# A change to a kernel

A Trainium2 kernel in Tile. Each change is traced through the code before it is run; then its result is given, and at the end why.

## The inputs

From the reference program:

~~~python
D_MODEL = 1024
BATCH = 1
SEQ = 256
DEPTH = 2
HEAD_DIM = 64
DIL_GROUPS = ((128, 1), (512, 4), (2048, 16))
HEADS_PER_DIL_GROUP = 4
N_HEADS_A = HEADS_PER_DIL_GROUP * len(DIL_GROUPS)
N_HEADS_B = 6
N_HEADS_C = 6
N_HEADS = N_HEADS_A + N_HEADS_B + N_HEADS_C
MIX_WIDTH = N_HEADS * HEAD_DIM
WIDTH_A = HEADS_PER_DIL_GROUP * HEAD_DIM
WIDTH_B = N_HEADS_B * HEAD_DIM
WIDTH_C = N_HEADS_C * HEAD_DIM
ROPE_DIM = HEAD_DIM // 4
ROPE_THETA = 500000.0
MOBA_BLOCK = 256
MOBA_TOPK = 3
MOBA_QCHUNK = 32
SB_QBLOCK = 128
D_FF = 4 * D_MODEL
N_BRANCHES = 3
NORM_EPS = 1e-6
IN_COLS = 3 * MIX_WIDTH + N_BRANCHES * D_MODEL
GRID_W = 64
CTX_LEN = 256
MIX_WIDTH_2 = D_MODEL
GROUP_WIDTH = MIX_WIDTH_2 // 2
N_Q_HEADS = GROUP_WIDTH // HEAD_DIM
N_KV_HEADS = N_Q_HEADS // 4
KV_WIDTH = N_KV_HEADS * HEAD_DIM
HYENA_WIDTH = GROUP_WIDTH
HYENA_ORDER = 2
HYENA_SHORT_CONV = 3
HYENA_EMB = 33
HYENA_HIDDEN = 64
HYENA_DECAY_TARGET = 1e-2
HYENA_SHORT_DECAY_PCT = 0.3
Q_BLOCK = 128
def setup_inputs(seed=0):
    out = dict(first_inputs(seed))
    for name, value in second_inputs(seed + 1).items():
        if name != "x":
            out[name + "_2"] = value
    return out
def setup_inputs(seed=0):
    import zlib
    import numpy as np
    out = dict(_drawn_inputs(seed))
    spreads = {}
    factors = {'glob_q_norm_2': 8.0,
     'glob_k_norm_2': 8.0,
     'hy_conv_b_2': 2.932,
     'win_q_norm_2': 8.0,
     'win_k_norm_2': 8.0,
     'win_sink_2': 8.0,
     'nat_q_norm_2': 8.0,
     'nat_k_norm_2': 8.0,
     'nat_rpb_2': 36.111}
    for name, (base, spread) in spreads.items():
        noise = np.random.default_rng([zlib.crc32(name.encode()), seed]).standard_normal(out[name].shape)
        drawn = base * np.exp(spread * noise) if base else spread * noise
        out[name] = jnp.asarray(drawn.astype(out[name].dtype))
    for name, factor in factors.items():
        out[name] = (out[name] * factor).astype(out[name].dtype)
    return out
~~~

## The kernel

This version passes the check below. Parts that the changes do not touch are left out, as marked.

~~~python
import math
from contextlib import ExitStack
import numpy as np
import concourse.bass as bass
import concourse.tile as tile
from concourse import mybir
F32 = mybir.dt.float32
F32R = mybir.dt.float32r
AF = mybir.ActivationFunctionType
ALU = mybir.AluOpType
PSUM = bass.MemoryType.PSUM
P = 128
T = 256
D = 1024
NCH = D // P
EPS = 1e-6
NEG = -1e30
def _rope1():
    inv = np.exp(np.float32(-math.log(500000.0)) * np.arange(0, 16, 2, dtype=np.float32) / np.float32(16)).astype(np.float32)
    ang = np.arange(T, dtype=np.float32)[:, None] * inv[None, :]
    cos, sin = np.cos(ang).T.astype(np.float32), np.sin(ang).T.astype(np.float32)
    c, s = np.ones((P, T), np.float32), np.zeros((P, T), np.float32)
    for h in (0, 64):
        c[h:h + 8], c[h + 8:h + 16] = cos, cos
        s[h:h + 8], s[h + 8:h + 16] = -sin, sin
    return c, s
# ... lines 27 to 31 left out
    add = lambda m: np.where(m, 0.0, NEG).astype(np.float32)
# ... lines 33 to 39 left out
    tri = -(kk[:, None] >= kk[None, :]).astype(np.float32)
# ... lines 41 to 51 left out
MAGIC = 12582912.0
SIN = [(-1.0) ** i / math.factorial(2 * i + 1) for i in range(10)]
TWO_PI = (6.28125, 0.0019353071795864769)
HYPOS = 33
SHUF8 = [i ^ 8 if i < 16 else i for i in range(32)]
QK_A = [("q", 0), ("q", 1), ("q", 2), ("q", 3), ("q", 4), ("q", 5), ("k", 0), ("k", 1), ("k", 2), ("k", 3), ("k", 4), ("k", 5)]
QK_B = [("q", 6), ("q", 7), ("k", 6), ("k", 7), ("q", 8), ("k", 8)]
QK_C = [("q", 9), ("q", 10), ("k", 9), ("k", 10), ("q", 11), ("k", 11)]
QK_ORDER = QK_A + QK_B + QK_C
GATE_ORDER = [b * 8 + 2 * i + j for i in range(4) for b in range(3) for j in range(2)]
HYPOS = 33
PERM = np.concatenate([np.arange(64) + 64 * h for p in range(4) for h in (p, p + 4)])
# ... lines 64 to 92 left out
    ft = np.concatenate([np.cos(th * t * 2 * j), np.cos(th * t * (2 * j + 1)), np.sin(th * t * 2 * j), np.sin(th * t * (2 * j + 1))], 1)
    ft[:, 256] = 0.0
    nyq = np.stack([np.cos(math.pi * t[:, 0]), 0 * t[:, 0]], 1)
    sh = t + 0.5
# ... lines 97 to 110 left out
def _fm_tiles(w):
    k, f = w.shape
    return w.reshape(k // P, P, f // P, P).transpose(2, 1, 0, 3).reshape(f // P, P, k)
def _tm_tiles(w, n):
    f = w.shape[1]
    return w.reshape(4, 2, P, f // n, n).transpose(3, 0, 2, 1, 4).reshape(4 * (f // n), P, 2 * n)
def _layout(inputs):
# ... lines 118 to 124 left out
        cols = np.concatenate([np.arange(P) + (0 if t == "q" else 1536) + P * i for t, i in QK_ORDER])
        qk.append(_fm_tiles(w[:, cols]))
        vv.append(_tm_tiles(w[:, 3072:4608], 384))
        cols = np.concatenate([np.arange(P) + 4608 + P * i for i in GATE_ORDER])
# ... lines 129 to 139 left out
    at = lambda names, sizes: dict(zip(names, np.cumsum((0,) + sizes)))
    off = at(("aq", "ak", "av", "hu", "ag", "hg"), (512, 128, 128, 1536, 512, 512))
    r = lambda t, n, p=False: off[t] + (PERM if p else np.arange(n))
    cols = np.concatenate([r("hu", 1536), r("ak", 256), r("aq", 512, True), r("ag", 512, True), r("hg", 512)])
    out["w2e"] = _fm_tiles(w[0][:, cols])
    off = at(("wq", "wk", "wv", "nq", "nk", "nv", "wg", "ng"), (512, 128, 128, 512, 512, 512, 512, 512))
    cols = np.concatenate([r("wk", 256), r("nk", 512), r("wq", 512, True), r("nq", 512), r("wg", 512, True), r("ng", 512)])
# ... lines 147 to 150 left out
    ada = a["w_ada_2"].reshape(2, NCH, P, 3072)
# ... lines 152 to 154 left out
    pair = lambda v: np.concatenate([v, v])[:, None]
# ... lines 156 to 172 left out
    ci = np.clip(cl[None, :] - cl[:, None] + 15, 0, 30)
    bias = np.where(ok[None], a["nat_rpb_2"][0][:, ri, ci], np.float32(NEG))
    out["rpb"] = bias.reshape(8, 2, P, T).transpose(0, 2, 1, 3).reshape(8, P, 2 * T)
    out.update(_C2)
    return {k: np.ascontiguousarray(v, dtype=np.float32) for k, v in out.items()}
class _K:
    NU = 52
    def __init__(self, tc, ctx, ins):
        self.tc, self.nc, self.ins = tc, tc.nc, ins
        pool = lambda n, **kw: ctx.enter_context(tc.tile_pool(name=n, bufs=1, **kw))
        self.res, self.wp, self.up, self.tp = pool("res"), pool("w"), pool("u"), pool("t")
        self.ps = pool("ps", space=PSUM)
    def psum(self, tag="mm"):
        return self.ps.tile([P, 512], F32, name="ps_" + tag, tag=tag, bufs={"mm": 3, "s": 3, "t": 1, "o": 1}[tag])
    def u(self, name, dtype=F32, shape=(P, 512)):
        return self.up.tile(list(shape), dtype, name=name, tag="u", bufs=self.NU)
    def pair(self, name):
        t = self.u(name, F32R)
        return t[:, :T], t[:, T:]
    def t2(self, name, dtype=F32, tag="q"):
        return self.tp.tile([P, 512], dtype, name=name, tag="t2" + tag, bufs={"a": 6, "q": 5, "h": 5}[tag])
    def t1(self, name, cols=T, tag="q"):
        if cols != T:
            return self.tp.tile([P, cols], F32, name=name, tag=f"t{cols}", bufs=24)
        return self.tp.tile([P, T], F32, name=name, tag="t1" + tag, bufs={"a": 2, "q": 6}[tag])
    def tmp(self, name, cols):
        return self.t1(name) if cols == T else self.t2(name)
    def load(self, src, name="c"):
        t = self.u(name)
        t = t[:src.shape[0], :src.shape[1]]
        self.nc.sync.dma_start(t, src)
        return t
    def table(self, after=()):
        ins = self.nc.scalar.preload_act_table_set("natural_log_exp_and_others")
        for i in after:
            self.tc.add_manual_dep(ins.ins, i.ins.name, mybir.DependencyInfo(mybir.DependencyClass.NoSync, mybir.DependencyReason.DATA),
                                   reason="behind the sigmoids")
    def split(self, hi, lo, v):
        self.nc.scalar.copy(hi, v)
        self.nc.vector.tensor_sub(lo, v, hi)
    def raw(self, src, n=1024):
        t = self.wp.tile([P, 1024], F32, name="raw", tag="raw", bufs=5)
        self.nc.sync.dma_start(t[:, :n], src)
        return t[:, :n]
    def weights(self, src, n=1024):
        raw = self.raw(src, n)
        hi = self.wp.tile([P, 1024], F32R, name="hi", tag="hi", bufs=3)
        lo = self.wp.tile([P, 1024], F32R, name="lo", tag="lo", bufs=3)
        self.split(hi[:, :n], lo[:, :n], raw)
        return hi, lo
    def mm3(self, out, w, x, start, stop):
        mm = self.nc.tensor.matmul
        (wh, wl), (xh, xl) = w, x
        mm(out, wh, xh, start=start, stop=False)
        mm(out, wh, xl, start=False, stop=False)
        mm(out, wl, xh, start=False, stop=stop)
    def fm(self, out, w, at, acts, start=True, stop=True):
        hi, lo = w
        n = len(acts)
        for c in range(n):
            s = slice((at + c) * P, (at + c + 1) * P)
            self.mm3(out, (hi[:, s], lo[:, s]), acts[c], start and c == 0, stop and c == n - 1)
    def tm(self, srcs, n, hs, emit):
        acc = {(i, t): self.psum("s" if i else "mm") for i in range(len(hs)) for t in range(2)}
        for c2, src in enumerate(srcs):
            hi, lo = self.weights(src, 2 * n)
            for (i, t), p in acc.items():
                s = slice(t * P, (t + 1) * P)
                for c in (2 * c2, 2 * c2 + 1):
                    cs = slice((c % 2) * n, (c % 2 + 1) * n)
                    xh, xl = hs[i][c]
                    self.mm3(p[:, :n], (xh[:, s], xl[:, s]), (hi[:, cs], lo[:, cs]), c == 0, c == NCH - 1)
        for (i, t), p in acc.items():
            emit(i, t, p[:, :n])
    def rsqrt(self, r, v, t):
        nc = self.nc
        nc.vector.tensor_scalar(t, v, EPS, None, op0=ALU.add)
        nc.scalar.activation(r, t, AF.Ln)
        nc.scalar.activation(r, r, AF.Exp, scale=-0.5)
        nc.vector.tensor_mul(t, t, r)
        nc.vector.scalar_tensor_tensor(t, t, -0.5, r, op0=ALU.mult, op1=ALU.mult)
        nc.vector.scalar_tensor_tensor(r, t, 1.5, r, op0=ALU.add, op1=ALU.mult)
    def square(self, acc, x, first):
        nc = self.nc
        if first:
            nc.scalar.activation(acc, x, AF.Square)
        else:
            sq = self.t1("sq")
            nc.scalar.activation(sq, x, AF.Square)
            nc.gpsimd.tensor_add(acc, acc, sq)
    def acc(self):
        return self.tp.tile([P, T], F32, name="acc", tag="acc", bufs=2)
    def rstd(self, acc):
        p = self.psum()
        self.nc.tensor.matmul(p[:, :T], self.mean, acc, start=True, stop=True)
        r = self.tp.tile([P, T], F32, name="rstd", tag="rstd", bufs=3)
        self.rsqrt(r, p[:, :T], self.t1("nt"))
        return r
    def sigmoids(self, pairs):
        nc = self.nc
        with self.tc.issue_after(self.last_exp.ins):
            done = [nc.scalar.activation(out, x, AF.Sigmoid) for out, x in pairs]
        self.table(done)
    def exp(self, *args, **kw):
        self.last_exp = self.nc.scalar.activation(*args, **kw)
    def exp_rows(self, sb, mn, scale, src=None):
        ls = self.t1("ls", 1)
        self.exp(sb, sb if src is None else src, AF.Exp, scale=scale, bias=mn, accum_out=ls)
        return ls
def _bc(ap, n):
    return ap[:, None, :].to_broadcast([P, n, ap.shape[-1]])
def _v3(t):
    return t.rearrange("p (a b) -> p a b", b=T)
def _half(half):
    return slice(half * 64, half * 64 + 64)
def block1(k, x, layers=(0, 1), fill=None):
    nc, ins = k.nc, k.ins
    g1 = k.res.tile([P, 40], F32, name="g1")
    nc.scalar.dma_start(g1, ins["g1"])
    acc = k.acc()
    for c in range(NCH):
        k.square(acc, x[c], c == 0)
    def gx(c, gi):
        g = g1[:, gi * 8 + c:gi * 8 + c + 1]
        hi, lo = k.pair("h")
        nc.scalar.activation(hi, x[c], AF.Copy, scale=g)
        nc.vector.scalar_tensor_tensor(lo, x[c], g, hi, op0=ALU.mult, op1=ALU.subtract)
        return hi, lo
    h = [gx(c, 2 * layers[0]) for c in range(NCH)]
    ct = [k.load(ins["c1"][:, 256 + 512 * i:768 + 512 * i], "c1") for i in range(5)]
    ropec, ropes = ct[0][:, :T], ct[0][:, T:]
    maska = (ct[1][:, :384], (ct[2], ct[3][:, :T]))
    maskb = (ct[1][:, 384:], (ct[3][:, T:],))
    maskc, tri = ct[4][:, :384], ct[4][:, 384:]
    for l in layers:
        rstd = rtok = None
        qkt, vt, oT = {}, {}, []
        def rstd_tok():
            p = k.psum()
            for t in range(2):
                nc.tensor.matmul(p[:, 2 * t:2 * t + 2], acc[:, t * P:(t + 1) * P], k.mean[:, :2], start=True, stop=True)
            r = k.t1("rtok", 4)
            k.rsqrt(r, p[:, :4], k.t1("ntok", 4))
            return r
        def qk_block(b, rope):
            nonlocal rstd, rtok
            p = k.psum()
            for f in range(2):
# ... lines 321 to 335 left out
        def v_group(n):
            def emit(i, t, p):
                v = k.u("v")[:, :384]
                nc.scalar.activation(v, p, AF.Copy, scale=rtok[:, 2 * t:2 * t + 1])
                vt[n, t] = v
            k.tm([ins["wv"][l, 4 * n + i] for i in range(4)], 384, [h], emit)
        def pv(o, head, half, pT, start, stop):
            n, off = divmod(head, 6)
            w = lambda t: vt[n, t][:, off * 64:off * 64 + 64]
            nc.tensor.matmul(o[_half(half), :T], w(0), pT[:, :T], start=start, stop=False)
            nc.tensor.matmul(o[_half(half), P:T], w(1), pT[:, T:T + P], start=False, stop=stop)
        def softmax_head(o, half, hs, masks):
            ps, ng = _half(half), len(hs)
            prob = []
# ... lines 350 to 382 left out
        def stick_head(o, half, hd):
# ... lines 384 to 395 left out
            nc.tensor.matmul(lp[:, :T], tri, e[:, :T], start=True, stop=False)
            nc.tensor.matmul(lp[:, P:T], k.neg1, e[:, T:T + P], start=False, stop=True)
            nc.tensor.matmul(lp[:, T:T + P], tri, e[:, T:T + P], start=True, stop=True)
            nc.vector.tensor_add(a, lp[:, :384], z)
            k.exp(a, a, AF.Exp)
            pv(o, hd, half, a, True, True)
        def head_pair(fn):
            o = k.psum("o")
            for half in range(2):
                fn(o, half)
            hi, lo = k.pair("oT")
            k.split(hi, lo, o[:, :T])
            oT.append((hi, lo))
        for b in range(6):
            qk_block(b, True)
        v_group(0)
        v_group(1)
        for p in range(2):
            head_pair(lambda o, half: softmax_head(o, half, [g * 4 + 2 * p + half for g in range(3)], maska))
        for b in range(6, 9):
            qk_block(b, True)
# ... lines 417 to 450 left out
        acc = k.acc()
# ... lines 452 to 458 left out
        for hf in range(2):
            u = []
            for b in range(8 * hf, 8 * hf + 8):
# ... lines 462 to 464 left out
                if rs2 is None:
                    rs2 = k.rstd(acc)
                    nc.vector.tensor_mul(rs2, rs2, rs2)
                    acc = k.acc()
                if fill:
                    fill(l, 1)
                r, uh, ul = k.t2("r"), k.u("uh", F32R), k.u("ul", F32R)
                nc.scalar.activation(r, p, AF.Relu)
                nc.vector.tensor_mul(r, r, r)
                k.split(uh, ul, r)
                for f in range(2):
                    s = slice(f * T, (f + 1) * T)
                    u.append((uh[:, s], ul[:, s]))
            if hf:
                h = []
                if fill:
                    fill(l, 2)
            for c in range(NCH):
                p = k.psum()
                for q in range(2):
                    k.fm(p[:, :T], k.weights(ins["wd"][l, 2 * hf + q, c]), 0, u[8 * q:8 * q + 8], q == 0, q == 1)
                t = k.t1("dn")
                nc.vector.tensor_mul(t, p[:, :T], rs2)
                nc.vector.tensor_add(x[c], x[c], t)
                if fill:
                    fill(l, 1)
                if hf:
                    if l != layers[-1]:
                        h.append(gx(c, 2 * l + 2))
                    k.square(acc, x[c], c == 0)
    rf = k.rstd(acc)
    for c in range(NCH):
        nc.vector.scalar_tensor_tensor(x[c], x[c], g1[:, 32 + c:33 + c], rf, op0=ALU.mult, op1=ALU.mult)
def ada(k):
    nc, ins, g2 = k.nc, k.ins, k.g2
    sc = k.res.tile([P, NCH, 2], F32, name="sc")
    e = k.res.tile([P, NCH, 2], F32, name="sce")
    b = k.res.tile([P, 2, 24], F32, name="bada")
    out = k.res.tile([P, 2, 24, 2], F32, name="adaT")
    nc.sync.dma_start(sc, ins["cond"])
    nc.sync.dma_start(b, ins["bada"])
    yield [(e, sc)]
    nc.vector.tensor_mul(sc, sc, e)
    groups = [[(l, s) for s in range(4)] for l in range(2)] + [[(l, s) for l in range(2) for s in (4, 5)]]
    for i, group in enumerate(groups):
        ps = k.psum("o")
        for c in range(NCH):
            raws = [k.raw(ins["wada"][i, c, :, 1024 * n:1024 * n + 1024]) for n in range(2)]
            for g in range(4):
                nc.tensor.matmul(ps[32 * g:32 * g + 2, :], sc[:, c, :], raws[g // 2][:, 512 * (g % 2):512 * (g % 2) + 512],
                                 start=c == 0, stop=c == NCH - 1)
            yield
        rows = k.t2("rows")
        nc.gpsimd.memset(rows, 0.0)
        tp = k.psum("o")
        for g in range(4):
            r = slice(32 * g, 32 * g + 2)
            nc.scalar.copy(rows[r, :], ps[r, :])
        for j in range(4):
            nc.tensor.transpose(tp[:, j * P:(j + 1) * P], rows[:, j * P:(j + 1) * P], k.ident)
        tv = tp.rearrange("p (a b) -> p a b", b=P)
        for g, (l, s) in enumerate(group):
            nc.vector.tensor_tensor(out[:, l, 4 * s:4 * s + 4, :], tv[:, :, 32 * g:32 * g + 2],
                                    b[:, l, 4 * s:4 * s + 4, None].to_broadcast([P, 4, 2]), op=ALU.add)
    for l in range(2):
        v = out[:, l, 8:16, :]
        nc.vector.tensor_scalar(v, v, 1.0, None, op0=ALU.add)
        nc.vector.tensor_tensor(v, v, g2[:, 8 * l:8 * l + 8, None].to_broadcast([P, 8, 2]), op=ALU.mult)
    k.ada = out
def hyena_spectra(k):
    nc, ins = k.nc, k.ins
    hz = k.load(ins["hz"], "hz")
    hm = k.load(ins["hm"], "hm")
    h = hz
    for i in range(2):
        ps = k.psum("s")
        nc.tensor.matmul(ps[:64, :T], hm[:HYPOS, :64] if i == 0 else hm[:, 64:128], h, start=True, stop=True)
        a = k.u("ha")[:64, :T]
        n = k.t1("hn")[:64]
# ... lines 544 to 546 left out
        for part in TWO_PI:
            nc.vector.scalar_tensor_tensor(a, n, -part, a, op0=ALU.mult, op1=ALU.add)
        t, p = k.t1("ht")[:64], k.u("hp")[:64, :T]
        nc.vector.tensor_mul(t, a, a)
        nc.vector.tensor_scalar(p, t, SIN[-1], SIN[-2], op0=ALU.mult, op1=ALU.add)
        for cf in SIN[-3::-1]:
            nc.vector.tensor_mul(p, p, t)
            nc.vector.tensor_scalar(p, p, cf, None, op0=ALU.add)
        nc.vector.tensor_mul(p, p, a)
        h = p
    ft = []
    for t in range(2):
        raw = k.raw(ins["hft"][:, 512 * t:512 * t + 512], 512)
        hi, lo = k.u("fth", F32R), k.u("ftl", F32R)
        k.split(hi, lo, raw)
        ft.append((hi, lo))
    ny = k.res.tile([P, 4], F32, name="ny")
    nyr = k.res.tile([P, 4], F32R, name="nyr")
    nc.sync.dma_start(ny, ins["hny"])
    nc.scalar.copy(nyr, ny)
    dec = [k.load(ins["dec"][:, 512 * i:512 * i + 512], "dec") for i in range(3)]
    spec = []
    for o in range(2):
        w3 = [k.load(ins["hw3"][:, 512 * (2 * o + d):512 * (2 * o + d) + 512], "w3") for d in range(2)]
        skip = k.load(ins["skip"][:, 512 * o:512 * o + 512], "skip")
        f = {}
        sq = k.t2("fsq", tag="h")
        for t in range(2):
            for d in range(2):
                ps = k.psum("s")
                nc.tensor.matmul(ps, h[:, t * P:(t + 1) * P], w3[d], start=True, stop=True)
                f[d, t] = k.u("f")
                nc.vector.tensor_mul(f[d, t], ps, dec[2 if (d, t) == (1, 0) else t])
                if (d, t) == (0, 0):
                    nc.scalar.activation(sq, f[d, t], AF.Square)
                else:
                    s2 = k.t2("fs2", tag="h")
                    nc.scalar.activation(s2, f[d, t], AF.Square)
                    nc.gpsimd.tensor_add(sq, sq, s2)
        ps = k.psum("s")
        nc.tensor.matmul(ps, k.ones, sq, start=True, stop=True)
        r = k.u("fr")
        k.rsqrt(r, ps, k.t2("fn", tag="h"))
        eo = {}
        for t in range(2):
            for i, op in enumerate((ALU.add, ALU.subtract)):
                v = k.t2("fv", tag="h")
                hi, lo = k.u("fh", F32R), k.u("fl", F32R)
                nc.vector.tensor_tensor(v, f[0, t], f[1, t], op=op)
                k.split(hi, lo, v)
                eo[i, t] = (hi, lo)
        sp = {}
        for m, name in enumerate(("Ae", "Ao", "Be", "Bo")):
            ps = k.psum("s")
            for t in range(2):
                s = slice(P * m, P * m + P)
                k.mm3(ps, (ft[t][0][:, s], ft[t][1][:, s]), eo[m // 2, t], t == 0, t == 1)
            sp[name] = k.u(name)
            nc.vector.tensor_mul(sp[name], ps, r)
            if m < 2:
                nc.gpsimd.tensor_add(sp[name], sp[name], skip)
        sp["Ny"] = k.u("Ny")
        nc.gpsimd.tensor_copy(sp["Ny"], sp["Ae"])
        ps = k.psum("s")
        for t in range(2):
            for i in range(2):
                nc.tensor.matmul(ps[:2, :], nyr[:, 2 * t:2 * t + 2], eo[0, t][i], start=t + i == 0, stop=t + i == 2)
        nc.vector.tensor_mul(sp["Ny"][:1], ps[:1, :], r[:1])
        nc.vector.tensor_add(sp["Ny"][:1], sp["Ny"][:1], skip[:1])
        spec.append(sp)
    return spec
def block2(k, x, adaT, spec):
    nc, ins, g2 = k.nc, k.ins, k.g2
    adc = lambda l, which, c, j: adaT[:, l, 8 * which + c, j:j + 1]
    gcol = {n: 16 + i for i, n in enumerate(("gq", "gk", "wq", "wk", "nq", "nk"))}
    sink, cwo = 22, 30
    g8 = k.res.tile([P, 22], F32, name="g8")
    nc.vector.tensor_scalar(g8, g2[:, :22], 0.125, None, op0=ALU.mult)
    nsink = k.res.tile([P, 8], F32, name="nsink")
    nc.vector.tensor_scalar(nsink, g2[:, sink:sink + 8], -1.0, None, op0=ALU.mult)
    rope2 = k.load(ins["rope2"], "rope2")
    rc, rs = rope2[:, :T], rope2[:, T:]
    def context():
        cx = []
        for c in range(0, NCH, 2):
            t = k.u("cx")
            nc.sync.dma_start(_v3(t), ins["ctx"][:, c:c + 2])
            cx += [t[:, :T], t[:, T:]]
        return cx
    def modnorm(xs, l, j):
        acc = k.acc()
        for c in range(NCH):
            k.square(acc, xs[c], c == 0)
        r = k.rstd(acc)
        h = []
        for c in range(NCH):
            t = k.t1("mt")
            nc.vector.scalar_tensor_tensor(t, xs[c], adc(l, 1, c, j), r, op0=ALU.mult, op1=ALU.mult)
            hi, lo = k.pair("h")
            sh = adc(l, 0, c, j)
            nc.scalar.activation(hi, t, AF.Identity, bias=sh)
            nc.vector.scalar_tensor_tensor(lo, t, sh, hi, op0=ALU.add, op1=ALU.subtract)
            h.append((hi, lo))
        return h
    def proj(src, b, hs):
        ws = [k.weights(src[2 * b + f]) for f in range(2)]
        out = []
        for h in hs:
            p = k.psum()
            for f in range(2):
                k.fm(p[:, f * T:(f + 1) * T], ws[f], 0, h)
            out.append(p)
        return out
    def qknorm(p, n, g, rope, eighth, out):
# ... lines 661 to 670 left out
        sh = k.tmp("qsh", n)
# ... lines 672 to 676 left out
    def silu_in(p):
        out = k.u("sg")
        nc.vector.tensor_copy(out, p)
        return out
    def silus(ps):
        es = [k.t2("se") for _ in ps]
        k.sigmoids(list(zip(es, ps)))
        for e, p in zip(es, ps):
            nc.vector.tensor_mul(p, p, e)
        return [p[:, i * T:(i + 1) * T] for p in ps for i in range(2)]
    def values(p):
        vf, out = k.t1("vf"), k.u("vt")
        nc.scalar.copy(vf, p)
        tp = k.psum()
        for t in range(2):
            nc.tensor.transpose(tp[:, t * P:(t + 1) * P], vf[:, t * P:(t + 1) * P], k.ident)
        nc.scalar.copy(out[:, :T], tp[:, :T])
        return [out[:, :P], out[:, P:T]]
    def attend(o, half, q, keys, vs, mask=None, sc=None):
        ps = _half(half)
        nk = sum(a.shape[-1] for a in keys)
        n0 = keys[0].shape[-1] if mask is not None else 0
        nt = nk // P
        pT = [k.t2("pT", tag="a") for _ in range(nt // 2)]
        for t in range(2):
            sp = k.psum("s")
            at = 0
            for a in keys:
                n = a.shape[-1]
                nc.tensor.matmul(sp[:, at:at + n], q[ps, t * P:(t + 1) * P], a[ps], start=True, stop=True)
                at += n
            sb = k.t2("p", tag="a")
            mn = k.t1("mn", 1)
            nc.vector.tensor_reduce(mn, sp[:, n0:nk], mybir.AxisListType.X, ALU.max, negate=True)
            if sc is not None:
                nc.vector.tensor_tensor(mn, mn, nsink[:, sc:sc + 1], op=ALU.min)
            if mask is not None:
                m2 = k.t1("mn", 1)
                nc.vector.tensor_tensor_reduce(out=sb[:, :n0], in0=sp[:, :n0], in1=mask[:, t * T:t * T + n0], scale=-1.0, scalar=mn,
                                               op0=ALU.add, op1=ALU.min, accum_out=m2)
                mn = m2
            ls = k.exp_rows(sb[:, n0:nk], mn, 1.0, sp[:, n0:nk])
            if mask is not None:
                l2 = k.exp_rows(sb[:, :n0], mn, -1.0)
                nc.vector.tensor_add(ls, ls, l2)
            if sc is not None:
                es = k.t1("es", 1)
                nc.scalar.activation(es, g2[:, sink + sc:sink + sc + 1], AF.Exp, bias=mn)
                nc.vector.tensor_add(ls, ls, es)
            nc.vector.reciprocal(ls, ls)
            nc.vector.tensor_scalar(sb[:, :nk], sb[:, :nk], ls, None, op0=ALU.mult)
            tp = k.psum("t")
            for i in range(nt):
                nc.tensor.transpose(tp[:, i * P:(i + 1) * P], sb[:, i * P:(i + 1) * P], k.ident)
            for i in range(nt // 2):
                nc.scalar.copy(_v3(pT[i])[:, :, t * P:(t + 1) * P], tp[:, i * T:(i + 1) * T].rearrange("p (a b) -> p a b", b=P))
        for i in range(nt):
            nc.tensor.matmul(o[ps, :T], vs[i][:, :64], _v3(pT[i // 2])[:, i % 2, :], start=i == 0, stop=i == nt - 1)
    def attend_pairs(fn, out):
        for i in range(2):
            os_ = k.u("os")
            for f in range(2):
                o = k.psum("o")
                for half in range(2):
                    fn(o, 2 * i + f, half)
                nc.scalar.copy(os_[:, f * T:(f + 1) * T], o[:, :T])
                out.append(os_[:, f * T:(f + 1) * T])
    def gated(o, sg, out):
        y = k.t1("y")
        nc.vector.tensor_mul(y, o, sg)
        hi, lo = k.pair("y")
        k.split(hi, lo, y)
        out.append((hi, lo))
    def project_out(l, ys, js, xs):
        for c in range(NCH):
            w = k.weights(ins["wo2"][l, c])
            for y, j, xx in zip(ys, js, xs):
                p = k.psum()
                k.fm(p[:, :T], w, 0, y)
                nc.vector.scalar_tensor_tensor(xx[c], p[:, :T], adc(l, 2, c, j), xx[c], op0=ALU.mult, op1=ALU.add)
    def tables():
        fw, gi = (k.u("fwh", F32R), k.u("fwl", F32R)), [(k.u("gih", F32R), k.u("gil", F32R)) for _ in range(2)]
        k.split(*fw, k.raw(ins["hfw"], 512))
        raw = k.raw(ins["hgi"])
        for i in range(2):
            k.split(*gi[i], raw[:, 512 * i:512 * i + 512])
        return fw, gi
    hs = [modnorm(context(), 0, 1), modnorm(x, 0, 0)]
    vs, qs, sg, os_ = [], [[], []], [[], []], [[], []]
    for s, p in enumerate(proj(ins["w2e"], 6, hs)):
        if s == 0:
            kt = k.u("kall")
        qknorm(p[:, :T], T, "gk", s == 1, False, kt[:, s * T:(s + 1) * T])
        vs += values(p[:, T:])
    for b in range(2):
        for s, p in enumerate(proj(ins["w2e"], 7 + b, hs)):
            q = k.u("q")
            qknorm(p, 512, "gq", s == 1, True, q)
# ... lines 775 to 778 left out
    parts = {}
    def hyena_in(b):
        for s, p in enumerate(proj(ins["w2e"], b, hs)):
            dst = k.u("part")
            parts[s, b // 2, b % 2] = dst
            for f in range(2):
                ch = 2 * b + f
                w = lambda i: g2[:, cwo + 4 * ch + i:cwo + 4 * ch + i + 1]
                a, q = dst[:, f * T:(f + 1) * T], p[:, f * T:(f + 1) * T]
                nc.scalar.activation(a, q, AF.Identity, scale=w(1), bias=w(3))
                nc.vector.scalar_tensor_tensor(a[:, 1:], q[:, :T - 1], w(0), a[:, 1:], op0=ALU.mult, op1=ALU.add)
                nc.vector.scalar_tensor_tensor(a[:, :T - 1], q[:, 1:], w(2), a[:, :T - 1], op0=ALU.mult, op1=ALU.add)
    def hyena_conv(s, o):
        A = spec[o]
        sides = []
        for op in (ALU.add, ALU.subtract):
            e = k.t2("he", tag="h")
            for i in range(2):
                z = _v3(parts[s, o, i])
                nc.vector.tensor_tensor(e[:, i * T:(i + 1) * T].rearrange("p (a b) -> p a b", a=2), z[:, :, :P], z[:, :, 255:127:-1], op=op)
            tp = k.psum()
            for c in range(4):
                nc.tensor.transpose(tp[:, c * P:(c + 1) * P], e[:, c * P:(c + 1) * P], k.ident)
            eh, el = k.t2("eh", F32R, "h"), k.t2("el", F32R, "h")
            k.split(eh, el, tp)
            sides.append((eh, el))
        Y = []
        for cols, ms in ((((0, 0), (1, 2)), (A["Ae"], A["Be"], A["Ny"])), (((1, 3), (0, 1)), (A["Ao"], A["Bo"], A["Ao"]))):
            zp = []
            for side, col in cols:
                q = k.psum("s")
                w = slice(P * col, P * col + P)
                k.mm3(q, (fw[0][:, w], fw[1][:, w]), sides[side], True, True)
                zp.append(q)
            for m0, m1, op in ((ms[0], ms[1], ALU.subtract), (ms[1], ms[2], ALU.add)):
                t0, t1 = k.t2("h0", tag="h"), k.t2("h1", tag="h")
                nc.vector.tensor_mul(t0, zp[0], m0)
                nc.vector.tensor_mul(t1, zp[1], m1)
                nc.gpsimd.tensor_tensor(t0, t0, t1, op=op)
                yh, yl = k.u("Yh", F32R), k.u("Yl", F32R)
                k.split(yh, yl, t0)
                Y.append((yh, yl))
        for i in range(2):
            out = k.psum()
            for c in (2 * i, 2 * i + 1):
                w = slice(c * P, c * P + P)
                for n, (yh, yl) in enumerate(Y):
                    gh, gl = gi[n // 2]
                    g = slice(T * (n % 2), T * (n % 2) + T)
                    k.mm3(out[:, (c % 2) * T:(c % 2) * T + T], (yh[:, w], yl[:, w]), (gh[:, g], gl[:, g]), n == 0, n == 3)
            nc.vector.tensor_mul(parts[s, o + 1, i], out, parts[s, o + 1, i])
    for b in range(4):
        hyena_in(b)
    fw, gi = tables()
    for s in range(2):
        hyena_conv(s, 0)
    for b in (4, 5):
        hyena_in(b)
    for s in range(2):
        hyena_conv(s, 1)
    for b in range(4):
        for s, p in enumerate(proj(ins["w2e"], 9 + b, hs)):
            sg[s].append(silu_in(p))
    sg = [silus(v) for v in sg]
    ys = [[], []]
    for s in range(2):
        for c in range(4):
            gated(os_[s][c], sg[s][c], ys[s])
        for c in range(4):
            gated(parts[s, 2, c // 2][:, (c % 2) * T:(c % 2) * T + T], sg[s][4 + c], ys[s])
    cx = context()
    project_out(0, ys, (1, 0), (cx, x))
    hs = [modnorm(cx, 1, 1), modnorm(x, 1, 0)]
    hx = hs[1:]
    band = k.load(ins["band"], "band")
    kw, vw = k.u("kw"), [None, None]
    for s, p in enumerate(proj(ins["w2o"], 0, hs)):
        qknorm(p[:, :T], T, "wk", s == 1, False, kw[:, (1 - s) * T:(2 - s) * T])
        vw[1 - s] = values(p[:, T:])
    vw = vw[0] + vw[1]
    q, sg, os_ = [], [], []
    def queries(b0, g, eighth):
        for b in range(2):
            p, = proj(ins["w2o"], b0 + b, hx)
            t = k.u("q")
            qknorm(p, 512, g, eighth, True, t)
            q.extend([t[:, :T], t[:, T:]])
# ... lines 866 to 873 left out
    def emit(s, t, p):
        vn[s, t] = k.u("vn")
        nc.scalar.copy(vn[s, t], p)
    k.tm([ins["w2v"][i] for i in range(4)], 512, hs, emit)
    def neighbours(o, pr, half):
        h = 2 * pr + half
        bias = k.load(ins["rpb"][h], "rpb")
        f = slice((pr % 2) * T, (pr % 2 + 1) * T)
        attend(o, half, q[4 + pr], [kn[pr // 2, s][:, f] for s in (1, 0)],
               [vn[s, t][:, h * 64:h * 64 + 64] for s in (1, 0) for t in range(2)], bias)
    attend_pairs(neighbours, os_)
    for b in range(4):
        p, = proj(ins["w2o"], 7 + b, hx)
        sg.append(silu_in(p))
    sg = silus(sg)
    ys = []
# ... lines 890 to 892 left out
def _program(tc, ins, out, stop=7):
    nc = tc.nc
    with ExitStack() as ctx:
        k = _K(tc, ctx, ins)
        k.table()
        x = [k.res.tile([P, T], F32, name=f"x{c}") for c in range(NCH)]
        for c in range(NCH):
            nc.scalar.dma_start(x[c], ins["x"][:, c])
        im = k.res.tile([P, 2 * P], F32, name="im")
        nc.scalar.dma_start(im, ins["c1"][:, :2 * P])
        k.ident, k.mean = im[:, :P], im[:, P:]
        k.neg1 = k.res.tile([P, P], F32, name="neg1")
        nc.gpsimd.memset(k.neg1, -1.0)
        got = {}
        bo = k.res.tile([P, 2 * P], F32, name="bo")
        k.g2 = k.res.tile([P, 78], F32, name="g2")
        k.blk, k.ones = bo[:, :P], bo[:, P:]
        steps = ada(k)
        def fill(l, at):
            if at == 0:
                if l == 0:
                    nc.sync.dma_start(bo, ins["blk"])
                    nc.sync.dma_start(k.g2, ins["g2"])
                return next(steps) if l == 0 else []
            if at == 1:
                next(steps, None)
            if (l, at) == (1, 2):
                for _ in steps:
                    pass
                got["spec"] = hyena_spectra(k)
        if stop & 3:
            block1(k, x, [l for l in range(2) if stop >> l & 1], fill if stop & 4 else None)
        if stop & 4:
            if not stop & 2:
                k.last_exp = nc.scalar.activation(k.neg1[:, :1], k.neg1[:, :1], AF.Copy)
                k.sigmoids(fill(0, 0))
                fill(1, 2)
            block2(k, x, k.ada, got["spec"])
        for c in range(NCH):
            nc.scalar.dma_start(out[:, c], x[c])
def kernel(**inputs):
    import concourse.bacc as bacc
    from concourse.bass_utils import run_bass_kernel_spmd
    arrays = _layout(inputs)
    nc = bacc.Bacc("TRN2", target_bir_lowering=False, num_devices=1)
    ins = {n: nc.dram_tensor(n, a.shape, mybir.dt.from_np(a.dtype), kind="ExternalInput").ap() for n, a in arrays.items()}
    out = nc.dram_tensor("out_0_dram", (P, NCH, T), F32, kind="ExternalOutput").ap()
    with tile.TileContext(nc) as tc:
        _program(tc, ins, out)
    r = run_bass_kernel_spmd(nc, [arrays], core_ids=[0])
    got = np.asarray(r.results[0]["out_0_dram"])
    return np.ascontiguousarray(got.transpose(2, 1, 0)).reshape(1, T, D)
~~~

## The check

Each version is built for the chip and then run in the instruction-level simulator with its race detector on. The run must end, and the outputs must be finite and agree with the reference within bounds. A version can fail by a data race, a semaphore race, a deadlock, NaN or inf, wrong values, a read of memory that it has not written, or a refusal by the build. The simulator fills memory that was never written with NaN and refuses most reads of bytes that still belong to an earlier tile. Tile gives a tile its slot at its first write; tiles of one tag take their slots in the order in which the code first writes them, while other ready work may be reordered; a deadlock over slots is found when the kernel is built. The race detector takes semaphore waits and drains, with what follows from them, as order. Queue order serves between TensorE's matmuls and transposes, except in the row-tile case below; on another engine it does not order a compute instruction's write after an earlier compute instruction's read, whatever the distance. It also counts as data races, when nothing orders them, two engines on one PSUM bank and 32-partition quadrant, reads included; two matmuls from different row tiles of one tiling mode into one bank and quadrant; and two Pool instructions in which different Q7 cores both read or both write the same 16 partitions, the cores being counted from each operand's start partition. A wait on an engine's compute instruction covers its earlier compute instructions. Most reads of SBUF or PSUM bytes last written under another tensor's name are refused, padding included.

## Change 1, to the kernel above

~~~diff
--- before.py
+++ after.py
@@ -176,7 +176,7 @@
     out.update(_C2)
     return {k: np.ascontiguousarray(v, dtype=np.float32) for k, v in out.items()}
 class _K:
-    NU = 52
+    NU = {"u": 36, "v": 16}
     def __init__(self, tc, ctx, ins):
         self.tc, self.nc, self.ins = tc, tc.nc, ins
         pool = lambda n, **kw: ctx.enter_context(tc.tile_pool(name=n, bufs=1, **kw))
@@ -184,10 +184,10 @@
         self.ps = pool("ps", space=PSUM)
     def psum(self, tag="mm"):
         return self.ps.tile([P, 512], F32, name="ps_" + tag, tag=tag, bufs={"mm": 3, "s": 3, "t": 1, "o": 1}[tag])
-    def u(self, name, dtype=F32, shape=(P, 512)):
-        return self.up.tile(list(shape), dtype, name=name, tag="u", bufs=self.NU)
-    def pair(self, name):
-        t = self.u(name, F32R)
+    def u(self, name, dtype=F32, tag="u"):
+        return self.up.tile([P, 512], dtype, name=name, tag=tag, bufs=self.NU[tag])
+    def pair(self, name, tag="u"):
+        t = self.u(name, F32R, tag)
         return t[:, :T], t[:, T:]
     def t2(self, name, dtype=F32, tag="q"):
         return self.tp.tile([P, 512], dtype, name=name, tag="t2" + tag, bufs={"a": 6, "q": 5, "h": 5}[tag])
@@ -197,8 +197,8 @@
         return self.tp.tile([P, T], F32, name=name, tag="t1" + tag, bufs={"a": 2, "q": 6}[tag])
     def tmp(self, name, cols):
         return self.t1(name) if cols == T else self.t2(name)
-    def load(self, src, name="c"):
-        t = self.u(name)
+    def load(self, src, name="c", tag="u"):
+        t = self.u(name, tag=tag)
         t = t[:src.shape[0], :src.shape[1]]
         self.nc.sync.dma_start(t, src)
         return t
@@ -299,14 +299,14 @@
         nc.vector.scalar_tensor_tensor(lo, x[c], g, hi, op0=ALU.mult, op1=ALU.subtract)
         return hi, lo
     h = [gx(c, 2 * layers[0]) for c in range(NCH)]
-    ct = [k.load(ins["c1"][:, 256 + 512 * i:768 + 512 * i], "c1") for i in range(5)]
-    ropec, ropes = ct[0][:, :T], ct[0][:, T:]
-    maska = (ct[1][:, :384], (ct[2], ct[3][:, :T]))
-    maskb = (ct[1][:, 384:], (ct[3][:, T:],))
-    maskc, tri = ct[4][:, :384], ct[4][:, 384:]
     for l in layers:
         rstd = rtok = None
         qkt, vt, oT = {}, {}, []
+        ct = [k.load(ins["c1"][:, 256 + 512 * i:768 + 512 * i], "c1") for i in range(5)]
+        ropec, ropes = ct[0][:, :T], ct[0][:, T:]
+        maska = (ct[1][:, :384], (ct[2], ct[3][:, :T]))
+        maskb = (ct[1][:, 384:], (ct[3][:, T:],))
+        maskc, tri = ct[4][:, :384], ct[4][:, 384:]
         def rstd_tok():
             p = k.psum()
             for t in range(2):
@@ -403,7 +403,7 @@
             o = k.psum("o")
             for half in range(2):
                 fn(o, half)
-            hi, lo = k.pair("oT")
+            hi, lo = k.pair("oT", "v")
             k.split(hi, lo, o[:, :T])
             oT.append((hi, lo))
         for b in range(6):
@@ -468,7 +468,7 @@
                     acc = k.acc()
                 if fill:
                     fill(l, 1)
-                r, uh, ul = k.t2("r"), k.u("uh", F32R), k.u("ul", F32R)
+                r, uh, ul = k.t2("r"), k.u("uh", F32R, "uv"[hf]), k.u("ul", F32R, "uv"[hf])
                 nc.scalar.activation(r, p, AF.Relu)
                 nc.vector.tensor_mul(r, r, r)
                 k.split(uh, ul, r)
@@ -477,8 +477,6 @@
                     u.append((uh[:, s], ul[:, s]))
             if hf:
                 h = []
-                if fill:
-                    fill(l, 2)
             for c in range(NCH):
                 p = k.psum()
                 for q in range(2):
@@ -492,6 +490,8 @@
                     if l != layers[-1]:
                         h.append(gx(c, 2 * l + 2))
                     k.square(acc, x[c], c == 0)
+    if fill:
+        fill(1, 3)
     rf = k.rstd(acc)
     for c in range(NCH):
         nc.vector.scalar_tensor_tensor(x[c], x[c], g1[:, 32 + c:33 + c], rf, op0=ALU.mult, op1=ALU.mult)
@@ -513,7 +513,8 @@
             for g in range(4):
                 nc.tensor.matmul(ps[32 * g:32 * g + 2, :], sc[:, c, :], raws[g // 2][:, 512 * (g % 2):512 * (g % 2) + 512],
                                  start=c == 0, stop=c == NCH - 1)
-            yield
+            if c < NCH - 1:
+                yield
         rows = k.t2("rows")
         nc.gpsimd.memset(rows, 0.0)
         tp = k.psum("o")
@@ -526,12 +527,13 @@
         for g, (l, s) in enumerate(group):
             nc.vector.tensor_tensor(out[:, l, 4 * s:4 * s + 4, :], tv[:, :, 32 * g:32 * g + 2],
                                     b[:, l, 4 * s:4 * s + 4, None].to_broadcast([P, 4, 2]), op=ALU.add)
+        yield
     for l in range(2):
         v = out[:, l, 8:16, :]
         nc.vector.tensor_scalar(v, v, 1.0, None, op0=ALU.add)
         nc.vector.tensor_tensor(v, v, g2[:, 8 * l:8 * l + 8, None].to_broadcast([P, 8, 2]), op=ALU.mult)
     k.ada = out
-def hyena_spectra(k):
+def hyena_spectra(k, spec):
     nc, ins = k.nc, k.ins
     hz = k.load(ins["hz"], "hz")
     hm = k.load(ins["hm"], "hm")
@@ -554,6 +556,7 @@
             nc.vector.tensor_scalar(p, p, cf, None, op0=ALU.add)
         nc.vector.tensor_mul(p, p, a)
         h = p
+        yield
     ft = []
     for t in range(2):
         raw = k.raw(ins["hft"][:, 512 * t:512 * t + 512], 512)
@@ -565,7 +568,7 @@
     nc.sync.dma_start(ny, ins["hny"])
     nc.scalar.copy(nyr, ny)
     dec = [k.load(ins["dec"][:, 512 * i:512 * i + 512], "dec") for i in range(3)]
-    spec = []
+    yield
     for o in range(2):
         w3 = [k.load(ins["hw3"][:, 512 * (2 * o + d):512 * (2 * o + d) + 512], "w3") for d in range(2)]
         skip = k.load(ins["skip"][:, 512 * o:512 * o + 512], "skip")
@@ -583,41 +586,70 @@
                     s2 = k.t2("fs2", tag="h")
                     nc.scalar.activation(s2, f[d, t], AF.Square)
                     nc.gpsimd.tensor_add(sq, sq, s2)
+                yield
         ps = k.psum("s")
         nc.tensor.matmul(ps, k.ones, sq, start=True, stop=True)
         r = k.u("fr")
         k.rsqrt(r, ps, k.t2("fn", tag="h"))
-        eo = {}
-        for t in range(2):
-            for i, op in enumerate((ALU.add, ALU.subtract)):
+        yield
+        for i, op in enumerate((ALU.add, ALU.subtract)):
+            eo = []
+            for t in range(2):
                 v = k.t2("fv", tag="h")
                 hi, lo = k.u("fh", F32R), k.u("fl", F32R)
                 nc.vector.tensor_tensor(v, f[0, t], f[1, t], op=op)
                 k.split(hi, lo, v)
-                eo[i, t] = (hi, lo)
-        sp = {}
-        for m, name in enumerate(("Ae", "Ao", "Be", "Bo")):
-            ps = k.psum("s")
-            for t in range(2):
-                s = slice(P * m, P * m + P)
-                k.mm3(ps, (ft[t][0][:, s], ft[t][1][:, s]), eo[m // 2, t], t == 0, t == 1)
-            sp[name] = k.u(name)
-            nc.vector.tensor_mul(sp[name], ps, r)
-            if m < 2:
-                nc.gpsimd.tensor_add(sp[name], sp[name], skip)
-        sp["Ny"] = k.u("Ny")
-        nc.gpsimd.tensor_copy(sp["Ny"], sp["Ae"])
-        ps = k.psum("s")
-        for t in range(2):
-            for i in range(2):
-                nc.tensor.matmul(ps[:2, :], nyr[:, 2 * t:2 * t + 2], eo[0, t][i], start=t + i == 0, stop=t + i == 2)
-        nc.vector.tensor_mul(sp["Ny"][:1], ps[:1, :], r[:1])
-        nc.vector.tensor_add(sp["Ny"][:1], sp["Ny"][:1], skip[:1])
-        spec.append(sp)
-    return spec
-def block2(k, x, adaT, spec):
+                eo.append((hi, lo))
+                yield
+            for m in range(2):
+                ps = k.psum("s")
+                for t in range(2):
+                    s = slice(P * (2 * i + m), P * (2 * i + m) + P)
+                    k.mm3(ps, (ft[t][0][:, s], ft[t][1][:, s]), eo[t], t == 0, t == 1)
+                sp = k.t2("sp", tag="h")
+                nc.vector.tensor_mul(sp, ps, r)
+                if i == 0:
+                    nc.gpsimd.tensor_add(sp, sp, skip)
+                nc.sync.dma_start(spec[o][:, 2 * i + m, :], sp)
+                if i + m == 0:
+                    ny = k.t2("Ny", tag="h")
+                    nc.gpsimd.tensor_copy(ny, sp)
+                    ps = k.psum("s")
+                    for t in range(2):
+                        for part in range(2):
+                            nc.tensor.matmul(ps[:2, :], nyr[:, 2 * t:2 * t + 2], eo[t][part], start=t + part == 0, stop=t + part == 2)
+                    nc.vector.tensor_mul(ny[:1], ps[:1, :], r[:1])
+                    nc.vector.tensor_add(ny[:1], ny[:1], skip[:1])
+                    nc.sync.dma_start(spec[o][:, 4, :], ny)
+                yield
+def context(k):
+    nc, ins = k.nc, k.ins
+    cx = []
+    for c in range(0, NCH, 2):
+        t = k.u("cx")
+        nc.sync.dma_start(_v3(t), ins["ctx"][:, c:c + 2])
+        cx += [t[:, :T], t[:, T:]]
+    return cx
+def modnorm(k, xs, l, j):
+    nc = k.nc
+    adc = lambda which, c: k.ada[:, l, 8 * which + c, j:j + 1]
+    acc = k.acc()
+    for c in range(NCH):
+        k.square(acc, xs[c], c == 0)
+    r = k.rstd(acc)
+    h = []
+    for c in range(NCH):
+        t = k.t1("mt")
+        nc.vector.scalar_tensor_tensor(t, xs[c], adc(1, c), r, op0=ALU.mult, op1=ALU.mult)
+        hi, lo = k.pair("h")
+        sh = adc(0, c)
+        nc.scalar.activation(hi, t, AF.Identity, bias=sh)
+        nc.vector.scalar_tensor_tensor(lo, t, sh, hi, op0=ALU.add, op1=ALU.subtract)
+        h.append((hi, lo))
+    return h
+def block2(k, x, spec):
     nc, ins, g2 = k.nc, k.ins, k.g2
-    adc = lambda l, which, c, j: adaT[:, l, 8 * which + c, j:j + 1]
+    adc = lambda l, which, c, j: k.ada[:, l, 8 * which + c, j:j + 1]
     gcol = {n: 16 + i for i, n in enumerate(("gq", "gk", "wq", "wk", "nq", "nk"))}
     sink, cwo = 22, 30
     g8 = k.res.tile([P, 22], F32, name="g8")
@@ -626,28 +658,6 @@
     nc.vector.tensor_scalar(nsink, g2[:, sink:sink + 8], -1.0, None, op0=ALU.mult)
     rope2 = k.load(ins["rope2"], "rope2")
     rc, rs = rope2[:, :T], rope2[:, T:]
-    def context():
-        cx = []
-        for c in range(0, NCH, 2):
-            t = k.u("cx")
-            nc.sync.dma_start(_v3(t), ins["ctx"][:, c:c + 2])
-            cx += [t[:, :T], t[:, T:]]
-        return cx
-    def modnorm(xs, l, j):
-        acc = k.acc()
-        for c in range(NCH):
-            k.square(acc, xs[c], c == 0)
-        r = k.rstd(acc)
-        h = []
-        for c in range(NCH):
-            t = k.t1("mt")
-            nc.vector.scalar_tensor_tensor(t, xs[c], adc(l, 1, c, j), r, op0=ALU.mult, op1=ALU.mult)
-            hi, lo = k.pair("h")
-            sh = adc(l, 0, c, j)
-            nc.scalar.activation(hi, t, AF.Identity, bias=sh)
-            nc.vector.scalar_tensor_tensor(lo, t, sh, hi, op0=ALU.add, op1=ALU.subtract)
-            h.append((hi, lo))
-        return h
     def proj(src, b, hs):
         ws = [k.weights(src[2 * b + f]) for f in range(2)]
         out = []
@@ -734,7 +744,7 @@
             nc.tensor.matmul(o[ps, :T], vs[i][:, :64], _v3(pT[i // 2])[:, i % 2, :], start=i == 0, stop=i == nt - 1)
     def attend_pairs(fn, out):
         for i in range(2):
-            os_ = k.u("os")
+            os_ = k.u("os", tag="v")
             for f in range(2):
                 o = k.psum("o")
                 for half in range(2):
@@ -761,7 +771,7 @@
         for i in range(2):
             k.split(*gi[i], raw[:, 512 * i:512 * i + 512])
         return fw, gi
-    hs = [modnorm(context(), 0, 1), modnorm(x, 0, 0)]
+    hs = [k.hc, modnorm(k, x, 0, 0)]
     vs, qs, sg, os_ = [], [[], []], [[], []], [[], []]
     for s, p in enumerate(proj(ins["w2e"], 6, hs)):
         if s == 0:
@@ -789,21 +799,21 @@
                 nc.vector.scalar_tensor_tensor(a[:, 1:], q[:, :T - 1], w(0), a[:, 1:], op0=ALU.mult, op1=ALU.add)
                 nc.vector.scalar_tensor_tensor(a[:, :T - 1], q[:, 1:], w(2), a[:, :T - 1], op0=ALU.mult, op1=ALU.add)
     def hyena_conv(s, o):
-        A = spec[o]
+        Ae, Ao, Be, Bo, Ny = sp[o]
         sides = []
         for op in (ALU.add, ALU.subtract):
             e = k.t2("he", tag="h")
             for i in range(2):
                 z = _v3(parts[s, o, i])
                 nc.vector.tensor_tensor(e[:, i * T:(i + 1) * T].rearrange("p (a b) -> p a b", a=2), z[:, :, :P], z[:, :, 255:127:-1], op=op)
-            tp = k.psum()
+            tp = k.psum("t")
             for c in range(4):
                 nc.tensor.transpose(tp[:, c * P:(c + 1) * P], e[:, c * P:(c + 1) * P], k.ident)
             eh, el = k.t2("eh", F32R, "h"), k.t2("el", F32R, "h")
             k.split(eh, el, tp)
             sides.append((eh, el))
         Y = []
-        for cols, ms in ((((0, 0), (1, 2)), (A["Ae"], A["Be"], A["Ny"])), (((1, 3), (0, 1)), (A["Ao"], A["Bo"], A["Ao"]))):
+        for cols, ms in ((((0, 0), (1, 2)), (Ae, Be, Ny)), (((1, 3), (0, 1)), (Ao, Bo, Ao))):
             zp = []
             for side, col in cols:
                 q = k.psum("s")
@@ -819,7 +829,7 @@
                 k.split(yh, yl, t0)
                 Y.append((yh, yl))
         for i in range(2):
-            out = k.psum()
+            out = k.psum("o")
             for c in (2 * i, 2 * i + 1):
                 w = slice(c * P, c * P + P)
                 for n, (yh, yl) in enumerate(Y):
@@ -830,12 +840,14 @@
     for b in range(4):
         hyena_in(b)
     fw, gi = tables()
-    for s in range(2):
-        hyena_conv(s, 0)
-    for b in (4, 5):
-        hyena_in(b)
-    for s in range(2):
-        hyena_conv(s, 1)
+    sp = []
+    for o in range(2):
+        sp.append([k.load(spec[o][:, i, :], "spec") for i in range(5)])
+        for s in range(2):
+            hyena_conv(s, o)
+        if o == 0:
+            for b in (4, 5):
+                hyena_in(b)
     for b in range(4):
         for s, p in enumerate(proj(ins["w2e"], 9 + b, hs)):
             sg[s].append(silu_in(p))
@@ -846,9 +858,9 @@
             gated(os_[s][c], sg[s][c], ys[s])
         for c in range(4):
             gated(parts[s, 2, c // 2][:, (c % 2) * T:(c % 2) * T + T], sg[s][4 + c], ys[s])
-    cx = context()
+    cx = context(k)
     project_out(0, ys, (1, 0), (cx, x))
-    hs = [modnorm(cx, 1, 1), modnorm(x, 1, 0)]
+    hs = [modnorm(k, cx, 1, 1), modnorm(k, x, 1, 0)]
     hx = hs[1:]
     band = k.load(ins["band"], "band")
     kw, vw = k.u("kw"), [None, None]
@@ -877,7 +889,7 @@
     k.tm([ins["w2v"][i] for i in range(4)], 512, hs, emit)
     def neighbours(o, pr, half):
         h = 2 * pr + half
-        bias = k.load(ins["rpb"][h], "rpb")
+        bias = k.load(ins["rpb"][h], "rpb", "v")
         f = slice((pr % 2) * T, (pr % 2 + 1) * T)
         attend(o, half, q[4 + pr], [kn[pr // 2, s][:, f] for s in (1, 0)],
                [vn[s, t][:, h * 64:h * 64 + 64] for s in (1, 0) for t in range(2)], bias)
@@ -903,31 +915,44 @@
         k.ident, k.mean = im[:, :P], im[:, P:]
         k.neg1 = k.res.tile([P, P], F32, name="neg1")
         nc.gpsimd.memset(k.neg1, -1.0)
-        got = {}
         bo = k.res.tile([P, 2 * P], F32, name="bo")
         k.g2 = k.res.tile([P, 78], F32, name="g2")
         k.blk, k.ones = bo[:, :P], bo[:, P:]
-        steps = ada(k)
+        dp = ctx.enter_context(tc.tile_pool(name="dp", bufs=1, space=bass.MemoryType.DRAM))
+        spec = [dp.tile([P, 5, 512], F32, name=f"spec{o}") for o in range(2)]
+        steps, more = ada(k), hyena_spectra(k, spec)
+        calls = 0
+        def rest():
+            yield from steps
+            k.hc = modnorm(k, context(k), 0, 1)
+            yield from more
         def fill(l, at):
+            nonlocal calls
             if at == 0:
                 if l == 0:
                     nc.sync.dma_start(bo, ins["blk"])
                     nc.sync.dma_start(k.g2, ins["g2"])
                 return next(steps) if l == 0 else []
             if at == 1:
-                next(steps, None)
-            if (l, at) == (1, 2):
-                for _ in steps:
+                calls += 1
+                if l == 1:
+                    next(left, None)
+                else:
+                    next(more, None)
+                    if calls % 2:
+                        next(steps, None)
+            if (l, at) == (1, 3):
+                for _ in left:
                     pass
-                got["spec"] = hyena_spectra(k)
+        left = rest()
         if stop & 3:
             block1(k, x, [l for l in range(2) if stop >> l & 1], fill if stop & 4 else None)
         if stop & 4:
             if not stop & 2:
                 k.last_exp = nc.scalar.activation(k.neg1[:, :1], k.neg1[:, :1], AF.Copy)
                 k.sigmoids(fill(0, 0))
-                fill(1, 2)
-            block2(k, x, k.ada, got["spec"])
+                fill(1, 3)
+            block2(k, x, spec)
         for c in range(NCH):
             nc.scalar.dma_start(out[:, c], x[c])
 def kernel(**inputs):
~~~

### Trace

1. Hunks in order.
- `NU` splits 52 slots into tags "u" (36) and "v" (16). `u`, `pair` and `load` take a tag.
- The five `ct` loads move into the layer loop.
- `oT` goes to "v". `uh`/`ul` go to "u" for hf=0 and "v" for hf=1.
- `fill(l, 2)` is removed; `fill(1, 3)` is added after the layers.
- `ada`: the c=7 yield moves behind the group's evacuation.
- `hyena_spectra` becomes a generator, uses "t2h" for `sp`/`ny`, and stores to DRAM tiles `spec[o]`.
- `context` and `modnorm` are hoisted; `hs[0]` becomes `k.hc`.
- `os_` and `rpb` go to "v". In `hyena_conv`, `tp` goes to PSUM "t" and `out` to "o". The spectra are reloaded into "u".
- `fill` interleaves `steps`, `more` and `left`.

2. Space. 36+16 = 52 tiles of [P,512] at 4 bytes, the same SBUF total. The PSUM tags still make 3+3+1+1 = 8 banks.

3. The fill schedule. Printed `fill(l, 1)` calls per layer: 8 (up) + 8 (down) per hf, 32 in all. The call site of `fill(l, 0)` and lines 417 to 450 are left out, so further calls there are not counted.
- `ada` has 1 + 3×8 = 25 yields. Layer 0 runs 16 of the 24 (odd calls), which closes groups 0 and 1.
- `more` has 2 + 1 + 2×(4+1+2×(2+2)) = 29 yields. Call 30 exhausts it, inside layer 0's hf=1 down loop.
- Layer 1: calls 1 to 8 run group 2. Call 9 runs the tail, sets `k.ada`, then builds `k.hc`.

4. Does `ada` hold PSUM "o" (1 slot) across attention? Group 1 closes on step 16, call 31, and its yield now follows the adds from `tv`. Group 2's `ps` opens on layer 1's call 1, after attention. On the printed calls the moved yield closes this.

5. Is "v" (16) enough? `oT`: 4+6+6 = 16 output heads give 8 pairs, read by the left-out projection before the MLP. hf=1 needs 8×2 = 16 tiles `uh`/`ul`, all read by the down loop: exactly 16. `fill` code takes no "v" tile. It fits with no slack.

6. "u" (36) in layer 0, hf=0. The 16 `uh`/`ul` tiles live until the c=7 down matmuls. The 8 `h` pairs of the MLP input are needed again by hf=1's up projection: `h = []` comes only under `if hf`, and `rs2` is applied after the down matmul. Their creation is left out (452 to 464); `gx` gives 8 "u" tiles. Base: 24. The `ct` tiles have no printed reader in the MLP and are released. That leaves 12 slots for hyena.
- Call 1: `hz`, `hm`, `ha`, `hp` written; afterwards `hm` and `hp` stay (2).
- Call 2: `hp` of i=1 stays (1).
- Call 3: `fth`/`ftl` ×2 (4), `dec` ×3: total 8.
- Call 4: `w3` ×2, `skip`, `f[0,0]`: 12.
- Call 5: `f[1,0]`: 13; `dec[2]` is needed again for o=1 and stays.
- Calls 6, 7: `f[0,1]`, `f[1,1]`: 15, then `w3` is released: 13.
- Call 8: `fr`: 14.

7. Line these up with `uh`/`ul`. `fill(l, 1)` comes before the allocation for block b, so call n precedes pair n.
- After call 6 and pair 6: 8 + 12 + 14 = 34.
- Call 7: 35, falling to 33 once its matmul has read `w3[1]` (`w3[0]` goes at call 6, lowering the earlier numbers by one). Pair 7: 8 + 14 + 13 = 35.
- Call 8 writes `fr`: 36. The tag is full.
- Pair 8 needs slots 37 and 38.

8. Can a slot come free for pair 8? Go through the holders.
- `h` (8): read by hf=1's up matmuls, written in the code after the hf=0 down loop.
- `uh`/`ul` pairs 1 to 7 (14): each is read in `k.fm(p[:, :T], ..., u[8 * q:8 * q + 8], ...)` for c = 0..7. For q=1, `u[8:16]` includes pair 8, so pairs 5 to 7 accumulate with it. The q=0 matmuls of c=7 need a "mm" slot (3) behind c=0, whose `tensor_mul(t, p[:, :T], rs2)` waits on the q=1 matmuls reading pair 8. None is released.
- `hp`, `ft` (4), `dec` (3): last read in o=1, into `f` tiles that are later "u" allocations.
- `f` (4): read for i=0 and i=1 into `v` ("t2h", 5 slots). These reads could run ahead: `v(0,0)`, `v(0,1)` take slots, but each `v` is released only by `k.split` into later "u" tiles `fh`/`fl`. In "t2h" write order `sp` and `ny` of i=0 come before `v(1,0)`, and `sp` needs `mm3` on `eo`, i.e. those later "u" tiles. So the i=1 reads cannot occur and all four `f` stay.
- `skip`, `fr`: read with `sp`, same block.
Tiles of one tag are first written in code order, so `fh`/`fl` cannot overtake pair 8. Pair 8 waits on a release that depends on pair 8 or on tiles behind it.

9. Does the count survive a different `h`? If those 8 tiles were not resident, go on to the down loop with 16 + 14 = 30. Calls 9, 10 add `fh`/`fl` ×4: 34; call 12 releases them and `skip`. That would fit. The finding therefore rests on the 8 `h` pairs being in "u"; the diff leaves `gx` at `k.pair("h")` with the default tag and changes nothing in lines 452 to 464. Reordering hf=1's up matmuls ahead does not free `h`: they need "mm" slots, written after the blocked down tiles. With `h` resident the down loop would need 8+16+14+4 = 42, six above the limit, so the margin is not one tile.

10. Remaining places.
- `spec[o][:, 0..4, :]` are all stored (2i+m = 0..3, and 4) before the loads in `block2`, on pool tiles that Tile tracks. Order Ae, Ao, Be, Bo, Ny matches the unpacking.
- `ny` is rebound after `nc.scalar.copy(nyr, ny)`, so `nyr` is unaffected.
- `k.hc` in layer 1 call 9: at most 8 + 16 + 4 `cx` + 8 = 36. `k.acc()` has 2 slots: the block's `acc` is first written only at hf=1, so it does not block.
- `ada`'s `rows = k.t2("rows")` and `tp` on "o": `tp` is written after `ps` is copied to `rows`.
- `bo` (`k.ones`) is loaded at `fill(0, 0)`, which must precede `steps`' second step and thus call 8.

11. Weighing. The slot cycle on tag "u" in layer 0's first MLP half holds on every schedule and is found when the kernel is built, before any simulated race or value error. The remaining doubt is the left-out creation of `h` and any unseen fill calls; earlier calls would leave hyena's resident tiles (8 or more) in "u" during attention or the MLP and shift rather than remove the pressure. The forecast is a deadlock over slots.

Verdict before the run: it deadlocks (chance of passing: 10 in 100).

### Result

The version deadlocked.

~~~text
DeadlockException: Deadlock detected!
Tile uh_3919 (needed by I-3923, InstTensorCopy from kernel.py::211) is waiting for a slot of tag 'u' of pool 'u' (bufs=36); all of that tag's slots are held by dec_3505, dec_3507, dec_3509, f_3596, f_3669, f_3752, f_3827, fr_3910, fth_3491, fth_3497, ftl_3492, ftl_3498, h_2936, h_2972, h_3010, h_3048, h_3086, h_3124, h_3162, h_3200, hp_3401, skip_3591, uh_3324, uh_3422, uh_3520, uh_3600, uh_3683, uh_3758, uh_3841, ul_3325, ul_3423, ul_3521, ul_3601, ul_3684, ul_3759, ul_3842.
Tile hi_4169 (needed by I-4171, InstTensorCopy from kernel.py::211) is waiting for a slot of tag 'hi' (without tag= or offset=, a tile's tag is its name) of pool 'w' (bufs=3); all of that tag's slots are held by hi_3958, hi_4036, hi_4106.
Tile raw_4350 (needed by I-4351, InstDMACopy from kernel.py::215) is waiting for a slot of tag 'raw' (without tag= or offset=, a tile's tag is its name) of pool 'w' (bufs=5); all of that tag's slots are held by raw_4167, raw_4197, raw_4242, raw_4272, raw_4320.
If the tiles on a line above must be live at the same time, raise bufs= for their tag or give some of them another tag.
  line 965, in kernel: with tile.TileContext(nc) as tc:
~~~

## Trying a fix

Steps 6 to 8 found it: the message's 36 "u" holders are 8 `h`, 14 `uh`/`ul` and 14 hyena tiles, so `uh_3919` waits. Hyena must start at hf=1. `hyena_conv` repeats the slip: 34 resident plus 8 `Yh`/`Yl`; "v" has room.

~~~diff
--- before.py
+++ after.py
@@ -826,5 +826,5 @@
                 nc.vector.tensor_mul(t1, zp[1], m1)
                 nc.gpsimd.tensor_tensor(t0, t0, t1, op=op)
-                yh, yl = k.u("Yh", F32R), k.u("Yl", F32R)
+                yh, yl = k.u("Yh", F32R, "v"), k.u("Yl", F32R, "v")
                 k.split(yh, yl, t0)
                 Y.append((yh, yl))
@@ -939,5 +939,7 @@
                     next(left, None)
                 else:
-                    next(more, None)
+                    if calls > 16:
+                        next(more, None)
+                        next(more, None)
                     if calls % 2:
                         next(steps, None)
~~~

Calls 17 to 32 give 32 steps for 29 yields, while `uh`/`ul` sit in "v"; hyena's roughly 20 tiles and 8 `h` stay below 36. "v" then holds 4 `os` and 8 `Y`. One place has no slack: the `spec` load beside 16 `hs`, 8 `part`, 6 tables and `rope2` (36). It fits by count; left-out holders could break it, or a fault in the reordered code could show. Chance of passing: 77 in 100.

The patched version passed the check.

The patched version passed; it was not run on a chip. The run confirms the 36-slot limit with hyena in calls 17 to 32, a cure by a smaller live set. "Hyena must start at hf=1" is too strong: another tag for hf=0's tiles could serve. The `Yh`/`Yl` hunk is not proven alone, and its counts guess at left-out uses of `rope2` and `os_`. Given up: hyena's interleaving with hf=0.

## Why change 1 failed

The rule comes from the check: tiles of one tag are first written in code order. Tile releases a slot only after its tile's last reader, and here every holder's last reader lies behind the waiting tile or needs it. In the passing kernel, `NU = 52` and a single `hyena_spectra` call at `fill(l, 2)`, after hf=1's up loop, protected these lines.

On a chip. The build stops while the instructions are being ordered, so no program exists and nothing reaches a chip.

The trace in hindsight. Steps 7 and 8 decided it: their count at pair 8 holds, slot for slot. Step 8 is wrong that `ft` is read into `f` tiles: its last readers are o=1's `k.mm3` calls on `eo`, which need later "u" tiles `fh`/`fl`, so the conclusion stands. Step 6 rested on left-out lines for the MLP's `h` pairs, and step 3 for the fill calls; the holders in the message settle both up to pair 8. Step 10's count for `k.hc` was not reached by the failing version. The patched version leaves the `steps` schedule as it was, so on the printed calls it builds `k.hc` at layer 1's call 9, and it passed. Step 10 did not count `Yh`/`Yl` in `block2`.

To carry over. When a pool tag is split or shrunk, or a generator's allocations are interleaved into another loop, count that tag's live tiles at each first write. Include tiles whose last reader lies after the loop or needs a later tile of the same tag.
